# A change to a kernel

A Trainium2 kernel in Tile. Each change is traced through the code before it is run; then its result is given, and at the end why.

## The inputs

From the reference program:

~~~python
D_MODEL = 2048
BATCH = 1
SEQ = 512
DEPTH = 1
CHUNK = 64
Q_BLOCK = 128
EPS = 1e-6
A_HEADS = 8
A_HEAD_DIM = 64
A_V_DIM = 2 * A_HEAD_DIM
A_WIDTH = A_HEADS * A_V_DIM
QK_COLS = A_HEADS * 2 * A_HEAD_DIM
G_GROUPS = 8
G_CHUNK = 128
G_GROUP_DIM = 128
G_WIDTH = G_GROUPS * G_GROUP_DIM
N_BRANCHES = 2
IN_COLS = 2 * QK_COLS + A_WIDTH + 2 * G_WIDTH + N_BRANCHES * D_MODEL
SPLITS = [QK_COLS, 2 * QK_COLS, 2 * QK_COLS + A_WIDTH, 2 * QK_COLS + A_WIDTH + 2 * G_WIDTH]
P_HEADS = 8
P_NKEYS = 128
P_NEXPERTS = P_NKEYS * P_NKEYS
P_KEY_DIM = 256
P_HALF = P_KEY_DIM // 2
P_TOPK = 16
P_TOKEN_BLOCK = 128
kernel_name = "hybrid_diffattn_gmlp_peer_block"
_first_inputs = setup_inputs
_narrow_inputs = setup_inputs
~~~

The reference program's inputs, by name, type and shape:

~~~text
x: float32 [1, 512, 2048]
attn_norm: float32 [1, 2048]
w_in: float32 [1, 2048, 9216]
diff_lambda: float32 [1, 4, 64]
diff_subln: float32 [1, 128]
gmlp_norm: float32 [1, 1024]
gmlp_ws: float32 [1, 8, 128, 128]
gmlp_bs: float32 [1, 8, 128]
w_branch_a: float32 [1, 1024, 2048]
w_branch_b: float32 [1, 1024, 2048]
w_out: float32 [1, 2048, 2048]
ffn_norm: float32 [1, 2048]
peer_wq: float32 [1, 2048, 2048]
peer_subkeys: float32 [1, 2, 128, 128]
peer_u: float32 [1, 16384, 2048]
peer_v: float32 [1, 16384, 2048]
final_norm: float32 [2048]
~~~

## The kernel

This version passes the check below.

~~~python
import math
from contextlib import ExitStack
import concourse.bass as bass
import concourse.tile as tile
from concourse import mybir
from concourse.masks import make_identity
F32 = mybir.dt.float32
BF16 = mybir.dt.bfloat16
F32R = mybir.dt.float32r
I32 = mybir.dt.int32
U32 = mybir.dt.uint32
AF = mybir.ActivationFunctionType
OP = mybir.AluOpType
AX = mybir.AxisListType
PSUM = bass.MemoryType.PSUM
DRAM = bass.MemoryType.DRAM
P = 128
D = 2048
T = 512
NT = T // P
KT = D // P
EPS = 1e-6
HEADS = 8
GROUPS = 8
TOPK = 16
NEXP = 16384
NE = NEXP // P
LAM_INIT = 0.8 - 0.6 * math.exp(0.0)
NEG = -3.0e38
NS = 1
TD = T - NS * P
SLOTS = HEADS * TOPK
VG = 8
GSTEP = 4
GCH = 16
NCH = TD // GCH
EARLY = 3
Q0, K0, V0, Z0, G0 = 0, 8, 16, 24, 40
def hybrid_block(ctx, tc, x, attn_norm, w_in, diff_lambda, diff_subln, gmlp_norm, wsT, gmlp_bs,
                 w_ab, w_out, ffn_norm, w_q, skT, uT, u_emb, v_emb, final_norm, out):
    nc = tc.nc
    mm = nc.tensor.matmul
    const = ctx.enter_context(tc.tile_pool(name="const", bufs=1))
    dram = ctx.enter_context(tc.tile_pool(name="dram", bufs=1, space=DRAM))
    small = ctx.enter_context(tc.tile_pool(name="small", bufs=2))
    ident = const.tile([P, P], F32, name="ident")
    make_identity(nc, ident)
    mhalf = const.tile([P, 1], F32, name="mhalf")
    nc.gpsimd.memset(mhalf, -0.5)
    subln = const.tile([P, 1], F32, name="subln")
    nc.gpsimd.dma_start(subln, diff_subln)
    gmn = const.tile([P, GROUPS], F32, name="gmn")
    nc.gpsimd.dma_start(gmn, gmlp_norm)
    iota_i = const.tile([P, P], I32, name="iota_i")
    nc.gpsimd.iota(iota_i, pattern=[[1, P]], base=0, channel_multiplier=0)
    iota_f = const.tile([P, P], F32, name="iota_f")
    nc.vector.tensor_copy(iota_f, iota_i)
    x1_d = dram.tile([T, D], F32, name="x1_d")
    ga_d = dram.tile([NE, P, TD], F32, name="ga_d")
    g_d = dram.tile([NCH, P, NE, GCH], F32, name="g_d")
    def rsqrt(ss, n, scale, name):
        v = small.tile([P, n], F32, name=name + "v")
        y = small.tile([P, n], F32, name=name + "y")
        t = small.tile([P, n], F32, name=name + "t")
        nc.vector.tensor_scalar(v, ss, scale, EPS, op0=OP.mult, op1=OP.add)
        nc.gpsimd.tensor_tensor(y, v, mhalf.to_broadcast([P, n]), op=OP.pow)
        nc.vector.tensor_mul(t, y, y)
        nc.vector.tensor_mul(t, t, v)
        nc.vector.tensor_scalar(t, t, -0.5, 1.5, op0=OP.mult, op1=OP.add)
        nc.vector.tensor_mul(y, y, t)
        return y
    def split_low(low, full, high):
        nc.vector.tensor_tensor(low, full, high.bitcast(F32), op=OP.subtract)
    def bcast_rows(ap, n):
        return bass.AP(tensor=ap.tensor, offset=ap.offset, ap=[[0, P], [1, n]])
    wp = ctx.enter_context(tc.tile_pool(name="wp", bufs=3))
    main = ExitStack()
    hp = main.enter_context(tc.tile_pool(name="hp", bufs=1, side="right"))
    pp_pool = main.enter_context(tc.tile_pool(name="pp", bufs=3, space=PSUM))
    pt_pool = main.enter_context(tc.tile_pool(name="pt", bufs=2, space=PSUM))
    def pp_tile(name="pp"):
        return pp_pool.tile([P, T], F32, tag="pp", name=name)
    def pt_tile(name="pt"):
        return pt_pool.tile([P, NT, P], F32, tag="pt", name=name)
    def load_split_ap(src, shape):
        raw = wp.tile(shape, F32, tag="raw", name="raw", bufs=4)
        nc.sync.dma_start(raw, src)
        hi = wp.tile(shape, F32R, tag="wh", name="wh")
        nc.scalar.copy(hi, raw)
        lo = wp.tile(shape, F32R, tag="wl", name="wl")
        split_low(lo, raw, hi)
        return hi, lo
    def load_split(src, half):
        return load_split_ap(src[:, 8 * half:8 * half + 8, :], [P, 8, P])
    def mm3(ps, hi, lo, xh, xl, k0, first, last, c0=0):
        for k in range(8):
            mm(ps, hi[:, k, :], xh[:, k0 + k, c0:], start=first and k == 0, stop=False)
            mm(ps, hi[:, k, :], xl[:, k0 + k, c0:], start=False, stop=False)
            mm(ps, lo[:, k, :], xh[:, k0 + k, c0:], start=False, stop=last and k == 7)
    def project(src, xh, xl, name="pp", c0=0):
        ps = pp_tile(name)[:, :T - c0]
        for half in range(2):
            hi, lo = load_split(src, half)
            mm3(ps, hi, lo, xh, xl, 8 * half, half == 0, half == 1, c0)
        return ps
    def transpose4(src):
        pt = pt_tile()
        for j in range(NT):
            nc.tensor.transpose(pt[:, j, :], src[:, j * P:(j + 1) * P], ident)
        return pt
    def norm_rows(pool, src, gain, tag):
        scr = pool.tile([P, D], F32, tag=tag, name="hn")
        ss = small.tile([P, 1], F32, name="ss")
        nc.scalar.activation(scr, src, AF.Square, accum_out=ss)
        r = rsqrt(ss, 1, 1.0 / D, "nr")
        nc.vector.scalar_tensor_tensor(scr, src, r, gain, op0=OP.mult, op1=OP.mult)
        return scr
    def to_columns(hn, tb, xh, xl):
        for q in range(KT // 4):
            pt = transpose4(hn[:, q * 512:(q + 1) * 512])
            sl = (slice(None), slice(4 * q, 4 * q + 4), slice(tb * P, (tb + 1) * P))
            nc.scalar.copy(xh[sl], pt)
            split_low(xl[sl], pt, xh[sl])
    hH = hp.tile([P, KT, T], F32R, tag="hH", name="hH")
    hL = hp.tile([P, KT, T], F32R, tag="hL", name="hL")
    with tc.tile_pool(name="pre", bufs=2) as pre:
        gain = pre.tile([P, D], F32, name="gain", bufs=1)
        nc.gpsimd.dma_start(gain, bcast_rows(attn_norm, D))
        for tb in range(NT):
            xt = pre.tile([P, D], F32, name="xt")
            nc.sync.dma_start(xt, x[tb * P:(tb + 1) * P, :])
            to_columns(norm_rows(pre, xt, gain, "hn"), tb, hH, hL)
    ab = ExitStack()
    abH, abL = [], []
    def branch_tiles(i):
        abp = ab.enter_context(tc.tile_pool(name=f"abp{i}", bufs=1, side="right"))
        abH.append(abp.tile([P, 8, T], F32R, name=f"abH{i}"))
        abL.append(abp.tile([P, 8, T], F32R, name=f"abL{i}"))
    branch_tiles(0)
    with tc.tile_pool(name="att", bufs=2) as att, tc.tile_pool(name="att1", bufs=1) as att1, \
            tc.tile_pool(name="pS", bufs=1, space=PSUM) as pS_pool:
        dist_i = att1.tile([P, T], I32, name="dist_i")
        nc.gpsimd.iota(dist_i, pattern=[[-1, T]], base=T - P, channel_multiplier=1)
        dist = att1.tile([P, T], F32, name="dist")
        nc.vector.tensor_copy(dist, dist_i)
        nc.vector.scalar_tensor_tensor(dist, dist, -1.0, dist, op0=OP.mult, op1=OP.max)
        nc.vector.memset(dist[0:64, T - 64:T], 1.0e30)
        dl = att1.tile([P, 4, 64], F32, name="dl")
        nc.gpsimd.dma_start(dl.rearrange("p a b -> p (a b)"), bcast_rows(diff_lambda, 256))
        lp = att1.tile([P, 2, 64], F32, name="lp")
        nc.vector.tensor_mul(lp, dl[:, 0::2, :], dl[:, 1::2, :])
        ls = att1.tile([P, 2], F32, name="ls")
        nc.vector.tensor_reduce(ls, lp, axis=AX.X, op=OP.add)
        le = att1.tile([P, 2], F32, name="le")
        nc.scalar.activation(le, ls, AF.Exp)
        nlam = att1.tile([P, 1], F32, name="nlam")
        nc.vector.tensor_sub(nlam, le[:, 1:2], le[:, 0:1])
        nc.vector.tensor_scalar(nlam, nlam, LAM_INIT, None, op0=OP.subtract)
        def attention_block(h, qb, qT, kT, vN, po):
            q0 = qb * P
            kv = q0 + P
            slope = 2.0 ** (-(h + 1))
            pS = pS_pool.tile([P, 2, T], F32, tag="pS", name="pS")
            for m in range(2):
                mm(pS[:, m, :kv], qT[m * 64:(m + 1) * 64, q0:kv], kT[m * 64:(m + 1) * 64, :kv],
                   start=True, stop=True)
            s = att.tile([P, 2, T], F32, name="s")
            dsl = dist[:, T - kv:].unsqueeze(1).to_broadcast([P, 2, kv])
            nc.vector.scalar_tensor_tensor(s[:, :, :kv], dsl, -8.0 * slope, pS[:, :, :kv],
                                           op0=OP.mult, op1=OP.add)
            nb = small.tile([P, 2], F32, name="nb")
            nc.vector.tensor_reduce(nb, s[:, :, :kv], axis=AX.X, op=OP.max)
            nc.vector.tensor_scalar(nb, nb, -0.125, None, op0=OP.mult)
            zs = small.tile([P, 2], F32, name="zs")
            for m in range(2):
                nc.scalar.activation(s[:, m, :kv], s[:, m, :kv], AF.Exp, bias=nb[:, m:m + 1],
                                     scale=0.125, accum_out=zs[:, m:m + 1])
            rz = small.tile([P, 2], F32, name="rz")
            nc.vector.reciprocal(rz, zs)
            nc.vector.tensor_mul(rz[:, 1:2], rz[:, 1:2], nlam)
            nc.vector.tensor_scalar(s[:, 1, :kv], s[:, 1, :kv], rz[:, 1:2], None, op0=OP.mult)
            nc.vector.scalar_tensor_tensor(s[:, 0, :kv], s[:, 0, :kv], rz[:, 0:1], s[:, 1, :kv],
                                           op0=OP.mult, op1=OP.add)
            pt = pt_tile("paT")
            for kb in range(qb + 1):
                nc.tensor.transpose(pt[:, kb, :], s[:, 0, kb * P:(kb + 1) * P], ident)
            aT = att.tile([P, NT, P], F32, name="aT")
            nc.scalar.copy(aT[:, :qb + 1, :], pt[:, :qb + 1, :])
            for kb in range(qb + 1):
                mm(po[:, qb, :], aT[:, kb, :], vN[:, kb, :], start=kb == 0, stop=kb == qb)
        for h in range(HEADS):
            heads = []
            for base in (Q0, K0, V0):
                ps = project(w_in[base + h], hH, hL, "qkv")
                t = att.tile([P, T], F32, tag=f"qkv{base}", name=f"qkv{base}")
                nc.scalar.copy(t, ps)
                heads.append(t)
            qT, kT, vT = heads
            vN = att.tile([P, NT, P], F32, name="vN")
            nc.vector.tensor_copy(vN, transpose4(vT))
            po = pS_pool.tile([P, NT, P], F32, tag="po", name="po")
            for qb in range(NT):
                attention_block(h, qb, qT, kT, vN, po)
            o = att.tile([P, NT, P], F32, name="o")
            nc.scalar.copy(o, po)
            sq = att.tile([P, NT, P], F32, name="sq", bufs=1)
            nc.vector.tensor_mul(sq, o, o)
            ms = small.tile([P, NT], F32, name="ms")
            nc.vector.tensor_reduce(ms, sq, axis=AX.X, op=OP.add)
            r = rsqrt(ms, NT, 1.0 / P, "ar")
            nc.vector.tensor_mul(o, o, r.unsqueeze(2).to_broadcast([P, NT, P]))
            pt = transpose4(o.rearrange("p a b -> p (a b)"))
            oT = att.tile([P, T], F32, name="oT")
            nc.vector.tensor_scalar(oT, pt.rearrange("p a b -> p (a b)"), subln, 1.0 - LAM_INIT,
                                    op0=OP.mult, op1=OP.mult)
            nc.scalar.copy(abH[0][:, h, :], oT)
            split_low(abL[0][:, h, :], oT, abH[0][:, h, :])
    branch_tiles(1)
    with tc.tile_pool(name="gm", bufs=2) as gm, tc.tile_pool(name="gm1", bufs=1) as gm1:
        ws = gm1.tile([P, GROUPS, P], F32, name="ws")
        nc.gpsimd.dma_start(ws, wsT)
        nc.gpsimd.affine_select(out=ws, in_=ws, compare_op=OP.is_ge, fill=0.0, base=0,
                                pattern=[[0, GROUPS], [1, P]], channel_multiplier=-1)
        bs = gm1.tile([P, GROUPS, P], F32, name="bs")
        nc.gpsimd.dma_start(bs.rearrange("p a b -> p (a b)"), bcast_rows(gmlp_bs, GROUPS * P))
        vv = gm1.tile([P, NT, GROUPS * P], F32, name="vv")
        for g in range(GROUPS):
            ps = project(w_in[Z0 + 8 + g], hH, hL, "vv")
            t = gm.tile([P, T], F32, tag="zt", name="zt")
            nc.scalar.activation(t, ps, AF.Gelu)
            nc.vector.tensor_copy(vv[:, :, g * P:(g + 1) * P], transpose4(t))
        ss = small.tile([P, NT], F32, name="vss")
        scr = gm1.tile([P, GROUPS * P], BF16, name="vscr")
        for c in range(NT):
            nc.scalar.activation(scr, vv[:, c, :], AF.Square, accum_out=ss[:, c:c + 1])
        r = rsqrt(ss, NT, 1.0 / (GROUPS * P), "gr")
        for c in range(NT):
            nc.vector.tensor_scalar(vv[:, c, :], vv[:, c, :], r[:, c:c + 1], None, op0=OP.mult)
        for g in range(GROUPS):
            ps = project(w_in[Z0 + g], hH, hL, "uu")
            ut = gm.tile([P, T], F32, tag="zt", name="ut")
            nc.scalar.activation(ut, ps, AF.Gelu)
            pt = pt_tile("psv")
            for c in range(NT):
                mm(pt[:, c, :], vv[:, c, g * P:(g + 1) * P], ws[:, g, :], start=True, stop=True)
            ob = gm.tile([P, NT, P], F32, name="ob")
            nc.vector.scalar_tensor_tensor(
                ob, pt, gmn[:, g:g + 1], bs[:, g, :].unsqueeze(1).to_broadcast([P, NT, P]),
                op0=OP.mult, op1=OP.add)
            obf = ob.rearrange("p a b -> p (a b)")
            nc.vector.tensor_mul(obf, obf, ut)
            nc.scalar.copy(abH[1][:, g, :], obf)
            split_low(abL[1][:, g, :], obf, abH[1][:, g, :])
    mid = ExitStack()
    mgp = mid.enter_context(tc.tile_pool(name="mgp", bufs=1))
    mT = mgp.tile([P, KT, T], F32, name="mT")
    with tc.tile_pool(name="gt", bufs=2) as gt:
        for n in range(KT):
            for br in range(2):
                pg = project(w_in[G0 + KT * br + n], hH, hL, "gate")
                sg = gt.tile([P, T], F32, name="sg")
                nc.scalar.activation(sg, pg, AF.Sigmoid)
                hi, lo = load_split(w_ab[n], br)
                pb = pp_tile("branch")
                mm3(pb, hi, lo, abH[br], abL[br], 0, True, True)
                if br == 0:
                    nc.vector.tensor_mul(mT[:, n, :], sg, pb)
                else:
                    nc.vector.tensor_mul(sg, sg, pb)
                    nc.vector.tensor_add(mT[:, n, :], mT[:, n, :], sg)
    ab.close()
    mH = hp.tile([P, KT, T], F32R, tag="hH", name="mH")
    mL = hp.tile([P, KT, T], F32R, tag="hL", name="mL")
    for n in range(KT):
        nc.scalar.copy(mH[:, n, :], mT[:, n, :])
        split_low(mL[:, n, :], mT[:, n, :], mH[:, n, :])
    mid.close()
    sparse = ExitStack()
    spp = sparse.enter_context(tc.tile_pool(name="spp", bufs=1, side="right"))
    with tc.tile_pool(name="res", bufs=1) as res, tc.tile_pool(name="res2", bufs=2) as res2:
        x1 = res.tile([P, NT, D], F32, name="x1")
        nc.sync.dma_start(x1, x.rearrange("(b p) d -> p b d", p=P))
        gain = res.tile([P, D], F32, name="gain2")
        nc.gpsimd.dma_start(gain, bcast_rows(ffn_norm, D))
        for n in range(KT):
            ps = project(w_out[n], mH, mL, "wo")
            t = res2.tile([P, T], F32, name="x1t")
            nc.scalar.copy(t, ps)
            pt = transpose4(t)
            sl = x1[:, :, n * P:(n + 1) * P]
            nc.vector.tensor_add(sl, sl, pt)
        h2H = hp.tile([P, KT, T], F32R, tag="hH", name="h2H")
        h2L = hp.tile([P, KT, T], F32R, tag="hL", name="h2L")
        for tb in range(NT):
            nc.gpsimd.dma_start(x1_d[tb * P:(tb + 1) * P, :], x1[:, tb, :])
            hn = norm_rows(spp if tb == 0 else res2, x1[:, tb, :], gain, f"hn2{tb == 0}")
            if tb == 0:
                h2n = hn
            to_columns(hn, tb, h2H, h2L)
    keep = ctx.enter_context(tc.tile_pool(name="keep", bufs=1))
    gat = ctx.enter_context(tc.tile_pool(name="gat", bufs=2))
    slot_e = keep.tile([P, SLOTS], I32, name="slot_e")
    slot_g = keep.tile([P, SLOTS], F32, name="slot_g")
    slot_a = keep.tile([P, SLOTS], F32, name="slot_a")
    rt = ExitStack()
    rtp = rt.enter_context(tc.tile_pool(name="rtp", bufs=1))
    rt2 = rt.enter_context(tc.tile_pool(name="rt2", bufs=2))
    pg_pool = rt.enter_context(tc.tile_pool(name="pg", bufs=2, space=PSUM))
    sk = rtp.tile([P, 2, P], F32, name="sk")
    nc.gpsimd.dma_start(sk, skT)
    score = [rtp.tile([P, 2 * HEADS, P], F32, name=f"score{tb}") for tb in range(EARLY, NT)]
    def lists(tb):
        k = tb % EARLY
        return (rtp.tile([P, 2 * HEADS, TOPK], F32, tag=f"tv{k}", name=f"tv{tb}"),
                rtp.tile([P, 2 * HEADS, TOPK], U32, tag=f"ti{k}", name=f"ti{tb}"))
    def top16(val, idx, src, scr):
        nc.vector.max(val[:, 0:8], src)
        nc.vector.max_index(idx[:, 0:8], val[:, 0:8], src)
        nc.vector.match_replace(scr, val[:, 0:8], src, NEG)
        nc.vector.max(val[:, 8:16], scr)
        nc.vector.max_index(idx[:, 8:16], val[:, 8:16], scr)
    def top_keys(tb, n, src):
        tv, ti = top[tb]
        scr = rt2.tile([P, P], F32, name="tscr")
        top16(tv[:, n, :], ti[:, n, :], src, scr)
    top = {tb: lists(tb) for tb in range(EARLY)}
    for n in range(2 * HEADS):
        ps = project(w_q[n], h2H, h2L, "wq")
        qt = rt2.tile([P, T], F32, name="qt")
        nc.scalar.copy(qt, ps)
        pt = pt_tile("psc")
        for tb in range(NT):
            mm(pt[:, tb, :], qt[:, tb * P:(tb + 1) * P], sk[:, n % 2, :], start=True, stop=True)
        for tb in range(EARLY, NT):
            nc.scalar.copy(score[tb - EARLY][:, n, :], pt[:, tb, :])
        for tb in range(EARLY):
            top_keys(tb, n, pt[:, tb, :])
    state = {}
    def route(tb):
        if tb >= EARLY:
            top[tb] = lists(tb)
            for n in range(2 * HEADS):
                top_keys(tb, n, score[tb - EARLY][:, n, :])
                yield 1.0
        tv, ti = top[tb]
        cv = rt2.tile([P, HEADS, TOPK], F32, name="cv")
        ci = rt2.tile([P, HEADS, TOPK], U32, name="ci")
        for h in range(HEADS):
            cand = rt2.tile([P, TOPK, TOPK], F32, name="cand", bufs=1)
            nc.vector.tensor_tensor(
                cand, tv[:, 2 * h, :].unsqueeze(2).to_broadcast([P, TOPK, TOPK]),
                tv[:, 2 * h + 1, :].unsqueeze(1).to_broadcast([P, TOPK, TOPK]), op=OP.add)
            scr = rt2.tile([P, TOPK * TOPK], F32, name="cscr", bufs=1)
            top16(cv[:, h, :], ci[:, h, :], cand.rearrange("p a b -> p (a b)"), scr)
            yield 2.0
        gate = slot_g.rearrange("p (h k) -> p h k", h=HEADS) if tb < NS else \
            rt2.tile([P, HEADS, TOPK], F32, name="gate", bufs=1)
        nc.vector.tensor_tensor(gate, cv, cv[:, :, 0:1].to_broadcast([P, HEADS, TOPK]),
                                op=OP.subtract)
        nc.scalar.activation(gate, gate, AF.Exp)
        gs = small.tile([P, HEADS], F32, name="gs")
        nc.vector.tensor_reduce(gs, gate, axis=AX.X, op=OP.add)
        nc.vector.reciprocal(gs, gs)
        nc.vector.tensor_mul(gate, gate, gs.unsqueeze(2).to_broadcast([P, HEADS, TOPK]))
        tif = rt2.tile([P, 2 * HEADS, TOPK], F32, name="tif", bufs=1)
        nc.vector.tensor_copy(tif, ti)
        yield 1.5
        pos = ci.rearrange("p a b -> p (a b)")
        cols = []
        for p in range(2):
            ru = rt2.tile([P, P], U32, name="ru", bufs=1)
            if p == 0:
                nc.vector.tensor_scalar(ru, pos, 4, None, op0=OP.logical_shift_right)
            else:
                nc.vector.tensor_scalar(ru, pos, 15, None, op0=OP.bitwise_and)
            rf = rt2.tile([P, HEADS, TOPK], F32, name="rf", bufs=1)
            nc.vector.tensor_copy(rf.rearrange("p a b -> p (a b)"), ru)
            sel = rt2.tile([P, HEADS, TOPK], F32, name=f"sel{p}", bufs=1)
            for hh in range(0, HEADS, 4):
                hs = slice(hh, hh + 4)
                oh = rt2.tile([P, 4, TOPK, TOPK], F32, name="oh", bufs=1)
                ohf = oh.rearrange("p h k r -> p (h k) r")
                nc.vector.tensor_tensor(
                    ohf, rf[:, hs].rearrange("p h k -> p (h k)").unsqueeze(2).to_broadcast([P, 64, TOPK]),
                    iota_f[:, :TOPK].unsqueeze(1).to_broadcast([P, 64, TOPK]), op=OP.is_equal)
                nc.vector.tensor_tensor(
                    oh, oh, tif[:, 2 * hh + p:2 * hh + 8:2, :].unsqueeze(2).to_broadcast([P, 4, TOPK, TOPK]),
                    op=OP.mult)
                nc.vector.tensor_reduce(sel[:, hs].rearrange("p h k -> p (h k)"), ohf, axis=AX.X, op=OP.add)
                yield 3.4
            cols.append(sel.rearrange("p h k -> p (h k)"))
        if tb < NS:
            ef = rt2.tile([P, SLOTS], F32, name="ef", bufs=1)
            nc.vector.scalar_tensor_tensor(ef, cols[0], float(P), cols[1], op0=OP.mult, op1=OP.add)
            nc.vector.tensor_copy(slot_e, ef)
            state[tb] = True
            return
        pt = pt_tile("prt")
        for j, t in enumerate(cols + [gate.rearrange("p a b -> p (a b)")]):
            nc.tensor.transpose(pt[:, j, :], t, ident)
        idx = rt2.tile([P, 2, P], F32, name="idx")
        nc.vector.tensor_copy(idx, pt[:, 0:2, :])
        rest = rt2.tile([P, P], F32, name="rest", bufs=1)
        nc.scalar.copy(rest, pt[:, 2, :])
        parts = rt2.tile([P, 3, P], F32, name="parts")
        part = rt2.tile([P, P], BF16, name="part", bufs=1)
        for j in range(3):
            nc.vector.tensor_copy(part, rest)
            nc.vector.tensor_copy(parts[:, j, :], part)
            if j < 2:
                nc.vector.tensor_sub(rest, rest, parts[:, j, :])
        yield 2.0
        state[tb] = (idx, parts)
    built = []
    def gate_ones(st, t0):
        idx, parts = st
        hot = []
        for p in range(2):
            o = rt2.tile([P, GSTEP, P], BF16, name=f"o{p}")
            nc.vector.tensor_tensor(
                o, iota_f.unsqueeze(1).to_broadcast([P, GSTEP, P]),
                idx[:, p, t0:t0 + GSTEP].unsqueeze(2).to_broadcast([P, GSTEP, P]), op=OP.is_equal)
            hot.append(o)
        og = []
        for i in range(3):
            o = rt2.tile([P, GSTEP, P], BF16, name=f"og{i}")
            for j in range(GSTEP):
                nc.scalar.mul(o[:, j, :], hot[1][:, j, :], parts[:, i, t0 + j:t0 + j + 1])
            og.append(o)
        return hot[0], og
    def gate_tokens(hot, og, td):
        pg = pg_pool.tile([P, GSTEP, P], F32, name="pgt")
        for j in range(GSTEP):
            for i in range(3):
                mm(pg[:, j, :], og[i][:, j, :], hot[:, j, :], start=i == 0, stop=i == 2)
        if td % GCH == 0:
            built.append(rtp.tile([P, NE, GCH], F32, tag="gs", name="gs", bufs=2))
        at = td % GCH
        nc.scalar.copy(built[-1][:, :, at:at + GSTEP].rearrange("p a t -> p t a"), pg)
        if at + GSTEP == GCH:
            nc.scalar.dma_start(g_d[td // GCH], built[-1])
    def gates():
        held = None
        for td in range(0, TD, GSTEP):
            tb, t0 = NS + td // P, td % P
            while tb not in state:
                yield False
            if held is not None:
                gate_tokens(*held)
            held = (*gate_ones(state[tb], t0), td)
            yield True
        gate_tokens(*held)
        yield True
    def routes():
        for tb in range(NT):
            yield from route(tb)
    paced = mybir.DependencyInfo(mybir.DependencyClass.Sync, mybir.DependencyReason.DATA)
    def spread(i, first, last, total):
        return max(0, min(total, (i + 1 - first) * total // (last - first)))
    def gather(table, s, after):
        g = gat.tile([P, D], F32, tag="gat", name="gat")
        got = nc.gpsimd.indirect_dma_start(
            out=g, out_offset=None, in_=table,
            in_offset=bass.IndirectOffsetOnAxis(ap=slot_e[:, s:s + 1], axis=0))
        tc.add_manual_dep(got.ins, after.ins.name, paced, reason="one row set for each part of the dense products")
        return g
    rgen, ggen = routes(), gates()
    credit, fetched, dotted, rows = 0.0, 0, 0, {}
    for i in range(NE):
        ps = project(uT[i], h2H, h2L, "pa", NS * P)
        ga = rt2.tile([P, TD], F32, name="ga")
        last = nc.scalar.activation(ga, ps, AF.Gelu)
        nc.scalar.dma_start(ga_d[i], ga)
        while dotted < fetched:
            g = rows.pop(dotted)
            nc.vector.scalar_tensor_tensor(g, g, 1.0, h2n, op0=OP.mult, op1=OP.mult,
                                           accum_out=slot_a[:, dotted:dotted + 1])
            dotted += 1
        if 0 in state:
            while fetched < spread(i, 8, NE - 1, SLOTS):
                rows[fetched] = gather(u_emb, fetched, last)
                fetched += 1
        credit += 5.0 if i < 6 else 2.0
        while credit > 0 and rgen is not None:
            cost = next(rgen, None)
            if cost is None:
                rgen = None
            else:
                credit -= cost
        if i >= 16 and (i - 16) % 10 != 9:
            next(ggen, None)
    assert rgen is None and dotted == fetched == SLOTS
    while next(ggen, None) is not None:
        pass
    rt.close()
    sparse.close()
    main.close()
    with tc.tile_pool(name="accp", bufs=1, side="right", reuse_waits="tile") as accp, \
            tc.tile_pool(name="vp", bufs=2, reuse_waits="tile") as vp, \
            tc.tile_pool(name="pv", bufs=6, space=PSUM, reuse_waits="tile") as pv_pool:
        nb = NT - NS
        def load_group(grp):
            es = slice(grp * VG, (grp + 1) * VG)
            ga = vp.tile([P, VG, TD], F32, name="vga")
            nc.sync.dma_start(ga, ga_d[es].rearrange("e p t -> p e t"))
            g = vp.tile([P, NCH, VG, GCH], F32, name="vg")
            nc.sync.dma_start(g, g_d[:, :, es, :].rearrange("c p e t -> p c e t"))
            return ga, g
        def prepare(grp, e):
            ga, g = loaded[grp]
            a = ga[:, e, :]
            av = a.rearrange("p (c t) -> p c t", c=NCH)
            nc.gpsimd.tensor_tensor(av, av, g[:, :, e, :], op=OP.mult)
            aH = vp.tile([P, TD], F32R, tag="aH", name="aH", bufs=2 * VG)
            nc.scalar.copy(aH, a)
            aL = vp.tile([P, TD], F32R, tag="aL", name="aL", bufs=2 * VG)
            split_low(aL, a, aH)
            return aH, aL
        NG = NE // VG
        loaded = {0: load_group(0), 1: load_group(1)}
        ready = {0: [prepare(0, e) for e in range(VG)]}
        acc = accp.tile([P, nb, D], F32, name="acc")
        acc0 = accp.tile([P, D], F32, name="acc0")
        fgain = accp.tile([P, D], F32, name="fgain")
        nc.scalar.activation(slot_a, slot_a, AF.Gelu)
        nc.vector.tensor_mul(slot_a, slot_a, slot_g)
        fetched, added = 0, 0
        for grp in range(NG):
            if 1 <= grp < NG - 1:
                loaded[grp + 1] = load_group(grp + 1)
            As = ready.pop(grp)
            ready[grp + 1] = []
            for q in range(4):
                cs = slice(512 * q, 512 * q + 512)
                pv = [pv_pool.tile([P, 512], F32, name="pvt") for _ in range(nb)]
                for w in range(VG // 2):
                    e0 = (grp * VG + 2 * w) * P
                    hi, lo = load_split_ap(
                        v_emb[e0:e0 + 2 * P, cs].rearrange("(e p) d -> p e d", p=P), [P, 2, 512])
                    for tb in range(nb):
                        ts = slice(tb * P, (tb + 1) * P)
                        for j in range(2):
                            aH, aL = As[2 * w + j]
                            first, last = w == 0 and j == 0, w == VG // 2 - 1 and j == 1
                            mm(pv[tb], aH[:, ts], hi[:, j, :], start=first, stop=False)
                            mm(pv[tb], aH[:, ts], lo[:, j, :], start=False, stop=False)
                            mm(pv[tb], aL[:, ts], hi[:, j, :], start=False, stop=last)
                if grp == 0 and q == 0:
                    nc.scalar.dma_start(acc, x1_d[NS * P:, :].rearrange("(b p) d -> p b d", p=P))
                    nc.scalar.dma_start(acc0, x1_d[:P, :])
                    nc.gpsimd.dma_start(fgain, bcast_rows(final_norm, D))
                for tb in range(nb):
                    last = nc.vector.tensor_add(acc[:, tb, cs], acc[:, tb, cs], pv[tb])
                while added < fetched:
                    g = rows.pop(added)
                    nc.vector.scalar_tensor_tensor(acc0, g, slot_a[:, added:added + 1], acc0,
                                                   op0=OP.mult, op1=OP.add)
                    added += 1
                while fetched < spread(4 * grp + q, 0, 4 * NG - 3, SLOTS):
                    rows[fetched] = gather(v_emb, fetched, last)
                    fetched += 1
                if grp + 1 < NG:
                    for e in (2 * q, 2 * q + 1):
                        ready[grp + 1].append(prepare(grp + 1, e))
        assert added == fetched == SLOTS
        for tb in range(NT):
            src = acc0 if tb < NS else acc[:, tb - NS, :]
            y = norm_rows(vp, src, fgain, "vga")
            nc.sync.dma_start(out[tb * P:(tb + 1) * P, :], y)
_ARGS = ["x", "attn_norm", "w_in", "diff_lambda", "diff_subln", "gmlp_norm", "wsT", "gmlp_bs", "w_ab",
         "w_out", "ffn_norm", "w_q", "skT", "uT", "u_emb", "v_emb", "final_norm"]
def _layout(inputs):
    import numpy as np
    a = {k: np.asarray(v) for k, v in inputs.items()}
    def tiles(w):
        k, n = w.shape
        return w.reshape(k // P, P, n // P, P).transpose(2, 1, 0, 3)
    got = {
        "x": a["x"].reshape(T, D),
        "attn_norm": a["attn_norm"].reshape(1, D),
        "w_in": tiles(a["w_in"][0]),
        "diff_lambda": a["diff_lambda"].reshape(1, 256),
        "diff_subln": a["diff_subln"].reshape(P, 1),
        "gmlp_norm": a["gmlp_norm"].reshape(GROUPS, P).T,
        "wsT": a["gmlp_ws"][0].transpose(2, 0, 1),
        "gmlp_bs": a["gmlp_bs"].reshape(1, GROUPS * P),
        "w_ab": np.concatenate([tiles(a["w_branch_a"][0]), tiles(a["w_branch_b"][0])], axis=2),
        "w_out": tiles(a["w_out"][0]),
        "ffn_norm": a["ffn_norm"].reshape(1, D),
        "w_q": tiles(a["peer_wq"][0]),
        "skT": a["peer_subkeys"][0].transpose(2, 0, 1),
        "uT": a["peer_u"][0].reshape(NE, P, KT, P).transpose(0, 3, 2, 1),
        "u_emb": a["peer_u"][0],
        "v_emb": a["peer_v"][0],
        "final_norm": a["final_norm"].reshape(1, D),
    }
    return {k: np.ascontiguousarray(got[k]) for k in _ARGS}
def kernel(**inputs):
    import concourse.bacc as bacc
    from concourse.bass_utils import run_bass_kernel_spmd
    nc = bacc.Bacc("TRN2", target_bir_lowering=False, num_devices=1)
    arrays, aps = {}, []
    for name, a in _layout(inputs).items():
        arrays[f"in_{name}"] = a
        aps.append(nc.dram_tensor(f"in_{name}", a.shape, mybir.dt.from_np(a.dtype),
                                  kind="ExternalInput").ap())
    out = nc.dram_tensor("out_y", (T, D), F32, kind="ExternalOutput").ap()
    with tile.TileContext(nc) as tc, ExitStack() as ctx:
        hybrid_block(ctx, tc, *aps, out)
    r = run_bass_kernel_spmd(nc, [arrays], core_ids=[0])
    return r.results[0]["out_y"].reshape(1, T, D)
~~~

## The check

Each version is built for the chip and then run in the instruction-level simulator with its race detector on. The run must end, and the outputs must be finite and agree with the reference within bounds. A version can fail by a data race, a semaphore race, a deadlock, NaN or inf, wrong values, a read of memory that it has not written, or a refusal by the build. The simulator fills memory that was never written with NaN and refuses most reads of bytes that still belong to an earlier tile. Tile gives a tile its slot at its first write; tiles of one tag take their slots in the order in which the code first writes them, while other ready work may be reordered; a deadlock over slots is found when the kernel is built. The race detector takes semaphore waits and drains, with what follows from them, as order. Queue order serves between TensorE's matmuls and transposes, except in the row-tile case below; on another engine it does not order a compute instruction's write after an earlier compute instruction's read, whatever the distance. It also counts as data races, when nothing orders them, two engines on one PSUM bank and 32-partition quadrant, reads included; two matmuls from different row tiles of one tiling mode into one bank and quadrant; and two Pool instructions in which different Q7 cores both read or both write the same 16 partitions, the cores being counted from each operand's start partition. A wait on an engine's compute instruction covers its earlier compute instructions. Most reads of SBUF or PSUM bytes last written under another tensor's name are refused, padding included.

## Change 1, to the kernel above

~~~diff
--- before.py
+++ after.py
@@ -464,109 +464,165 @@
             in_offset=bass.IndirectOffsetOnAxis(ap=slot_e[:, s:s + 1], axis=0))
         tc.add_manual_dep(got.ins, after.ins.name, paced, reason="one row set for each part of the dense products")
         return g
+    feed = [(uT[i][:, 8 * half:8 * half + 8, :], [P, 8, P]) for i in range(NE) for half in range(2)]
+    feed += [(v_emb[e0 * P:(e0 + 2) * P, 512 * q:512 * q + 512].rearrange("(e p) d -> p e d", p=P),
+              [P, 2, 512])
+             for g0 in range(0, NE, VG) for q in range(4) for e0 in range(g0, g0 + VG, 2)]
+    raws, halves = [], []
+    def weights(k):
+        while len(raws) < min(k + 7, len(feed)):
+            src, shape = feed[len(raws)]
+            raws.append(wp.tile(shape, F32, tag="raw", name="raw", bufs=4))
+            nc.sync.dma_start(raws[-1], src)
+            if len(halves) < min(k + 3, len(raws)):
+                split_next()
+        while len(halves) < min(k + 3, len(raws)):
+            split_next()
+        return halves[k]
+    def split_next():
+        src, shape = raws[len(halves)], feed[len(halves)][1]
+        hi = wp.tile(shape, F32R, tag="wh", name="wh")
+        nc.scalar.copy(hi, src)
+        lo = wp.tile(shape, F32R, tag="wl", name="wl")
+        split_low(lo, src, hi)
+        halves.append((hi, lo))
     rgen, ggen = routes(), gates()
-    credit, fetched, dotted, rows = 0.0, 0, 0, {}
+    credit, fetched, dotted, rows, last = 0.0, 0, 0, {}, None
+    ordered = ExitStack()
+    ordered.enter_context(tc.manual_schedule())
+    def finish(i, ps):
+        ga = rt2.tile([P, TD], F32, name="ga")
+        got = nc.scalar.activation(ga, ps, AF.Gelu)
+        nc.scalar.dma_start(ga_d[i], ga)
+        return got
+    before = None
     for i in range(NE):
-        ps = project(uT[i], h2H, h2L, "pa", NS * P)
-        ga = rt2.tile([P, TD], F32, name="ga")
-        last = nc.scalar.activation(ga, ps, AF.Gelu)
-        nc.scalar.dma_start(ga_d[i], ga)
-        while dotted < fetched:
-            g = rows.pop(dotted)
-            nc.vector.scalar_tensor_tensor(g, g, 1.0, h2n, op0=OP.mult, op1=OP.mult,
-                                           accum_out=slot_a[:, dotted:dotted + 1])
-            dotted += 1
-        if 0 in state:
-            while fetched < spread(i, 8, NE - 1, SLOTS):
-                rows[fetched] = gather(u_emb, fetched, last)
-                fetched += 1
-        credit += 5.0 if i < 6 else 2.0
-        while credit > 0 and rgen is not None:
-            cost = next(rgen, None)
-            if cost is None:
-                rgen = None
+        ps = pp_tile("pa")[:, :TD]
+        for half in range(2):
+            hi, lo = weights(2 * i + half)
+            mm3(ps, hi, lo, h2H, h2L, 8 * half, half == 0, half == 1, NS * P)
+            if half == 0:
+                if before is not None:
+                    last = finish(*before)
+                if i >= 16:
+                    next(ggen, None)
             else:
-                credit -= cost
-        if i >= 16 and (i - 16) % 10 != 9:
-            next(ggen, None)
-    assert rgen is None and dotted == fetched == SLOTS
-    while next(ggen, None) is not None:
-        pass
+                for s in range(dotted, min(fetched, spread(i - 2, 8, NE - 3, SLOTS))):
+                    g = rows.pop(s)
+                    nc.vector.scalar_tensor_tensor(g, g, 1.0, h2n, op0=OP.mult, op1=OP.mult,
+                                                   accum_out=slot_a[:, s:s + 1])
+                    dotted = s + 1
+                while fetched < spread(i, 8, NE - 3, SLOTS):
+                    rows[fetched] = gather(u_emb, fetched, last)
+                    fetched += 1
+                credit += 5.5 if i < 6 else 2.0
+                while credit > 0 and rgen is not None:
+                    cost = next(rgen, None)
+                    if cost is None:
+                        rgen = None
+                    else:
+                        credit -= cost
+        before = i, ps
+    finish(*before)
+    assert rgen is None and dotted == fetched == SLOTS, (rgen, dotted, fetched)
+    assert next(ggen, None) is None
     rt.close()
     sparse.close()
     main.close()
     with tc.tile_pool(name="accp", bufs=1, side="right", reuse_waits="tile") as accp, \
             tc.tile_pool(name="vp", bufs=2, reuse_waits="tile") as vp, \
             tc.tile_pool(name="pv", bufs=6, space=PSUM, reuse_waits="tile") as pv_pool:
-        nb = NT - NS
-        def load_group(grp):
-            es = slice(grp * VG, (grp + 1) * VG)
-            ga = vp.tile([P, VG, TD], F32, name="vga")
-            nc.sync.dma_start(ga, ga_d[es].rearrange("e p t -> p e t"))
-            g = vp.tile([P, NCH, VG, GCH], F32, name="vg")
-            nc.sync.dma_start(g, g_d[:, :, es, :].rearrange("c p e t -> p c e t"))
-            return ga, g
-        def prepare(grp, e):
-            ga, g = loaded[grp]
-            a = ga[:, e, :]
-            av = a.rearrange("p (c t) -> p c t", c=NCH)
-            nc.gpsimd.tensor_tensor(av, av, g[:, :, e, :], op=OP.mult)
-            aH = vp.tile([P, TD], F32R, tag="aH", name="aH", bufs=2 * VG)
-            nc.scalar.copy(aH, a)
-            aL = vp.tile([P, TD], F32R, tag="aL", name="aL", bufs=2 * VG)
-            split_low(aL, a, aH)
-            return aH, aL
-        NG = NE // VG
-        loaded = {0: load_group(0), 1: load_group(1)}
-        ready = {0: [prepare(0, e) for e in range(VG)]}
+        nb, NG = NT - NS, NE // VG
+        gas, gms, As = {}, {}, {}
+        def load_ga(grp):
+            if grp < NG:
+                gas[grp] = vp.tile([P, VG, TD], F32, name="vga")
+                nc.sync.dma_start(gas[grp], ga_d[grp * VG:(grp + 1) * VG].rearrange("e p t -> p e t"))
+        def load_g(grp):
+            if grp < NG:
+                gms[grp] = vp.tile([P, NCH, VG, GCH], F32, name="vg")
+                nc.sync.dma_start(
+                    gms[grp], g_d[:, :, grp * VG:(grp + 1) * VG, :].rearrange("c p e t -> p c e t"))
+        def gated(grp, e):
+            if grp < NG:
+                av = gas[grp][:, e, :].rearrange("p (c t) -> p c t", c=NCH)
+                nc.gpsimd.tensor_tensor(av, av, gms[grp][:, :, e, :], op=OP.mult)
+        def split_gated(grp, e):
+            if grp < NG:
+                a = gas[grp][:, e, :]
+                aH = vp.tile([P, TD], F32R, tag="aH", name="aH", bufs=2 * VG)
+                nc.scalar.copy(aH, a)
+                aL = vp.tile([P, TD], F32R, tag="aL", name="aL", bufs=2 * VG)
+                split_low(aL, a, aH)
+                As[grp, e] = aH, aL
+        def settle(q, pv):
+            cs = slice(512 * q, 512 * q + 512)
+            for tb in range(nb):
+                got = nc.vector.tensor_add(acc[:, tb, cs], acc[:, tb, cs], pv[tb])
+            return got
+        for grp in range(2):
+            load_ga(grp)
+            load_g(grp)
+        for e in range(VG):
+            gated(0, e)
+            split_gated(0, e)
         acc = accp.tile([P, nb, D], F32, name="acc")
         acc0 = accp.tile([P, D], F32, name="acc0")
         fgain = accp.tile([P, D], F32, name="fgain")
+        nc.scalar.dma_start(acc, x1_d[NS * P:, :].rearrange("(b p) d -> p b d", p=P))
+        nc.scalar.dma_start(acc0, x1_d[:P, :])
+        nc.scalar.dma_start(fgain, bcast_rows(final_norm, D))
         nc.scalar.activation(slot_a, slot_a, AF.Gelu)
         nc.vector.tensor_mul(slot_a, slot_a, slot_g)
-        fetched, added = 0, 0
-        for grp in range(NG):
-            if 1 <= grp < NG - 1:
-                loaded[grp + 1] = load_group(grp + 1)
-            As = ready.pop(grp)
-            ready[grp + 1] = []
-            for q in range(4):
-                cs = slice(512 * q, 512 * q + 512)
-                pv = [pv_pool.tile([P, 512], F32, name="pvt") for _ in range(nb)]
-                for w in range(VG // 2):
-                    e0 = (grp * VG + 2 * w) * P
-                    hi, lo = load_split_ap(
-                        v_emb[e0:e0 + 2 * P, cs].rearrange("(e p) d -> p e d", p=P), [P, 2, 512])
-                    for tb in range(nb):
-                        ts = slice(tb * P, (tb + 1) * P)
-                        for j in range(2):
-                            aH, aL = As[2 * w + j]
-                            first, last = w == 0 and j == 0, w == VG // 2 - 1 and j == 1
-                            mm(pv[tb], aH[:, ts], hi[:, j, :], start=first, stop=False)
-                            mm(pv[tb], aH[:, ts], lo[:, j, :], start=False, stop=False)
-                            mm(pv[tb], aL[:, ts], hi[:, j, :], start=False, stop=last)
-                if grp == 0 and q == 0:
-                    nc.scalar.dma_start(acc, x1_d[NS * P:, :].rearrange("(b p) d -> p b d", p=P))
-                    nc.scalar.dma_start(acc0, x1_d[:P, :])
-                    nc.gpsimd.dma_start(fgain, bcast_rows(final_norm, D))
+        fetched, added, k, before = 0, 0, 2 * NE, None
+        last = nc.vector.tensor_copy(slot_g, slot_a)
+        def add_row():
+            g = rows.pop(added)
+            nc.vector.scalar_tensor_tensor(acc0, g, slot_a[:, added:added + 1], acc0,
+                                           op0=OP.mult, op1=OP.add)
+        units = 4 * NG
+        for u in range(units):
+            grp, q = divmod(u, 4)
+            pv = [pv_pool.tile([P, 512], F32, name="pvt") for _ in range(nb)]
+            for w in range(VG // 2):
+                hi, lo = weights(k)
+                k += 1
                 for tb in range(nb):
-                    last = nc.vector.tensor_add(acc[:, tb, cs], acc[:, tb, cs], pv[tb])
-                while added < fetched:
-                    g = rows.pop(added)
-                    nc.vector.scalar_tensor_tensor(acc0, g, slot_a[:, added:added + 1], acc0,
-                                                   op0=OP.mult, op1=OP.add)
+                    ts = slice(tb * P, (tb + 1) * P)
+                    for j in range(2):
+                        aH, aL = As[grp, 2 * w + j]
+                        opens, ends = w == 0 and j == 0, w == VG // 2 - 1 and j == 1
+                        mm(pv[tb], aH[:, ts], hi[:, j, :], start=opens, stop=False)
+                        mm(pv[tb], aH[:, ts], lo[:, j, :], start=False, stop=False)
+                        mm(pv[tb], aL[:, ts], hi[:, j, :], start=False, stop=ends)
+                if w == 0:
+                    if before is not None:
+                        last = settle(*before)
+                    if q == 0:
+                        load_ga(grp + 2)
+                    if q == 2:
+                        load_g(grp + 2)
+                    gated(grp + 1, 2 * q)
+                    gated(grp + 1, 2 * q + 1)
+                    while fetched < spread(u, 0, units - 4, SLOTS):
+                        rows[fetched] = gather(v_emb, fetched, last)
+                        fetched += 1
+                elif w == 1:
+                    split_gated(grp + 1, 2 * q)
+                    split_gated(grp + 1, 2 * q + 1)
+                elif added < min(fetched, spread(u - 1, 0, units - 4, SLOTS)):
+                    add_row()
                     added += 1
-                while fetched < spread(4 * grp + q, 0, 4 * NG - 3, SLOTS):
-                    rows[fetched] = gather(v_emb, fetched, last)
-                    fetched += 1
-                if grp + 1 < NG:
-                    for e in (2 * q, 2 * q + 1):
-                        ready[grp + 1].append(prepare(grp + 1, e))
-        assert added == fetched == SLOTS
+            before = q, pv
+        while added < SLOTS:
+            add_row()
+            added += 1
+        settle(*before)
         for tb in range(NT):
             src = acc0 if tb < NS else acc[:, tb - NS, :]
             y = norm_rows(vp, src, fgain, "vga")
             nc.sync.dma_start(out[tb * P:(tb + 1) * P, :], y)
+        ordered.close()
 _ARGS = ["x", "attn_norm", "w_in", "diff_lambda", "diff_subln", "gmlp_norm", "wsT", "gmlp_bs", "w_ab",
          "w_out", "ffn_norm", "w_q", "skT", "uT", "u_emb", "v_emb", "final_norm"]
 def _layout(inputs):
~~~

### Trace

1. Hunks in order.
   - `feed`, `weights(k)` and `split_next()` replace `load_split_ap` in the last two phases. They use tags `raw` (bufs=4), `wh` and `wl` (pool bufs=3).
   - `tc.manual_schedule()` is entered before the expert loop and closed after the last output.
   - In the expert loop, `finish` runs half an iteration late, row dots are taken up to `spread(i - 2, ...)`, gathers go up to `spread(i, 8, NE - 3, SLOTS)`, and gates are called once per trip.
   - In the final phase, `load_ga`, `load_g`, `gated`, `split_gated`, `settle` and `add_row` are placed at w = 0, 1, 2, 3 of 64 units. Tags are `vga`, `vg` (2), `aH`, `aL` (16), `pvt` (6) and `gat` (2, unchanged). `fgain` moves to the scalar queue.

2. Generators. Do the counts satisfy the asserts? Route costs are 31.1 for block 0, 33.1 for blocks 1 and 2, and 49.1 for block 3, 146.4 in all. Credit is 33 by i=5 and then 2 per trip, so routing ends near i=62. State 0 exists at i=5, before the first gather at i=8, so `slot_e` is written and `last` is not None. Gates get 112 calls from i=16. They lose about six waiting for block 1 and need 97 yields plus an end, so `assert next(ggen, None) is None` holds. At i=127, `spread(125, 8, 125, 128)` is 128, so `dotted` reaches 128. These close.

3. PSUM. `pp` has three slots, and ps of i-1 is read by `finish` after the first half of i, so two are live. `pvt` has six: unit u opens three, and `settle` of u-1 comes after w=0, before unit u+1 needs those slots. Closed.

4. `vga` and `vg`. `load_ga(grp + 2)` at q=0 reuses the slot of grp. Its last reader is `split_gated(grp, 7)`, emitted at q=3 of grp-1. `aH` with 16 slots holds grp and grp+1, and the slot reused at grp+1 belongs to grp-1, whose matmuls are emitted. Closed.

5. `weights`. At k=0 seven raws are written and splits 0, 1, 2 are interleaved, so raws 3 to 6 are live in four slots. At k=1, raw 7's `nc.sync.dma_start(raws[-1], src)` is emitted before `split_next()` reads raw 3, whose slot it needs. The DMA is on SP and the split on ScalarE and VectorE. If `manual_schedule` keeps one global order, this blocks at once. If it keeps order per engine, SP waits while ScalarE goes on, and there is no cycle, because `wh` slot 0 is freed by the matmuls of k=0. The body of `manual_schedule` is not printed, so this place alone is only a possibility.

6. Row slots in the expert loop. At i=18, `spread` gives 11*128//117 = 12, while dots reach `spread(16)` = 9. Rows 9, 10, 11 are outstanding in two slots. Gather 11 on Pool waits for dot 9, emitted at i=19 on VectorE. Do any VectorE operations before that dot need a later Pool operation? Route, gate and split work use VectorE and ScalarE with no Pool result, so per-engine order leaves no cycle here. A global order would block.

7. Row slots in the final phase: how far do gathers run ahead of `add_row`? Gathers at w=0 reach `spread(u, 0, 60, 128)` = (u+1)*128//60. Within the units, adds occur only in the `elif` at w=2 and w=3, at most two per unit.
   - u=0: gathers 0 and 1; adds none, as `spread(-1)` = 0.
   - u=1: gathers 2 and 3 wait for adds 0 and 1, which come at w=2 and w=3 of u=1. Between them on VectorE stands the split at w=1, which needs `gated` emitted before those gathers on Pool. It passes under per-engine order.
   - In general unit u adds rows 2u-2 and 2u-1.
   - u=6: spread = 7*128//60 = 14. Gather 13 needs add 11, which is in u=6. Still fine.
   - u=7: spread = 8*128//60 = 17. Gathers 14, 15 and 16. Row 16 needs the slot of row 14.
   - Row 14 is added at u=8, w=2, since u=7 adds only 12 and 13.

8. Following u=8 (grp=2, q=0). Pool order: gather 16 (u=7, w=0), then `gated(grp + 1, 2 * q)`, that is `gated(3, 0)`, emitted at w=0 of u=8. The Trainium skill on engine queues states that GpSimdE's is strict FIFO, so `gated(3, 0)` stands behind gather 16. At w=1, `split_gated(3, 0)` runs `nc.scalar.copy(aH, a)`, which reads the product of `gated(3, 0)`, and then `split_low(aL, a, aH)` on VectorE, which reads `aH`. At w=2, `add_row()` for row 14 is emitted on VectorE behind that `split_low`.

9. Does that close a ring? Gather 16 waits for the release of row 14; row 14's only reader is the VectorE add behind `split_low(3, 0)`; that split waits for `gated(3, 0)`; that waits behind gather 16 on Pool. All four links hold whenever each engine keeps the written order, which is what entering `manual_schedule` appears to ask for. Only a scheduler free to lift the VectorE add over the split, or the Pool product over the gather, would escape. The gap does not heal: by u=58 spread is 125 while adds through u=57 reach 114.

10. The remainder. `spread` hits 128 at u=59 and the tail loop adds the last rows, so the sums would be right if the order could be met. `add_row` reads `added` from the enclosing function, so its index is current. In the final phase `last` is a VectorE instruction throughout. `nc.vector.tensor_copy(slot_g, slot_a)` overwrites `slot_g` after its last read in the multiply. No value fault appears.

11. Weighing. Three places ask for a slot before its release is written. The raw ring at k=1 and the dots at i=18 fail only under a global written order; the row ring at u=7 and u=8 forms a cycle even under order per engine. Every other buffer and count closed. The forecast is a deadlock over slots, expected to be found when the kernel is built, unless the unseen scheduling mode still reorders work.

Verdict before the run: it deadlocks (chance of passing: 14 in 100).

### Result

The version deadlocked.

~~~text
DeadlockException: Deadlock detected!
Tile gat_23432 (needed by I-23435, InstDMACopy from kernel.py::462) is waiting for a slot of tag 'gat' (without tag= or offset=, a tile's tag is its name) of pool 'gat' (bufs=2); all of that tag's slots are held by gat_23424, gat_23428.
Tile raw_23592 (needed by I-23593, InstDMACopy from kernel.py::476) is waiting for a slot of tag 'raw' (without tag= or offset=, a tile's tag is its name) of pool 'wp' (bufs=4); all of that tag's slots are held by raw_23468, raw_23493, raw_23521, raw_23560.
If the tiles on a line above must be live at the same time, raise bufs= for their tag or give some of them another tag.
  line 664, in kernel: with tile.TileContext(nc) as tc, ExitStack() as ctx:
~~~

## Trying a fix

Steps 7 to 9 found it: gat_23432 fits gather 16 at u=7; gat_23424 and gat_23428 hold rows 14 and 15. raw_23592 waits on splits stalled behind that ring. A repair must fetch only the two rows a unit adds; more `bufs` cannot, since the gap grows.

~~~diff
--- before.py
+++ after.py
@@ -605,5 +605,5 @@
                     gated(grp + 1, 2 * q)
                     gated(grp + 1, 2 * q + 1)
-                    while fetched < spread(u, 0, units - 4, SLOTS):
+                    while fetched < spread(u, 0, units, SLOTS):
                         rows[fetched] = gather(v_emb, fetched, last)
                         fetched += 1
@@ -611,5 +611,5 @@
                     split_gated(grp + 1, 2 * q)
                     split_gated(grp + 1, 2 * q + 1)
-                elif added < min(fetched, spread(u - 1, 0, units - 4, SLOTS)):
+                elif added < min(fetched, spread(u - 1, 0, units, SLOTS)):
                     add_row()
                     added += 1
~~~

With 64 units, `spread` is 2(u+1): unit u gathers rows 2u and 2u+1 and adds rows 2u-2 and 2u-1 before the next `gated`. Counts through u=6 are unchanged, and they were scheduled. Gathers reach 128 at u=63, and the tail adds the last two rows. No buffer grows. The remaining risk is a race or a later fault that the build stop hid; the regular pattern makes passing likely. Chance of passing: 83 in 100.

The patched version passed the check.

The pass confirms that pacing over 64 units closes the row ring; the version was not run on a chip. It cures the fault: the adds still lag the gathers by one unit, but the lag no longer grows. "a repair must fetch only the two rows" is too strong, and "more `bufs` cannot" too: ten slots would order the old pacing, if they fit. Given up is the four-unit margin: rows 126 and 127 now arrive in the last unit.

## Why change 1 failed

The deciding rule, from the result and the code, is that under `tc.manual_schedule()` each engine keeps the written order. The kernel before the change also wrote a triple (rows 20 to 22 at u=10, with 61 as divisor) ahead of `prepare`, and their adds after it. Nothing held that order: the free scheduler likely moved the products past the gather.

On a chip. The build stops while the instructions are being ordered, so no program exists and nothing reaches a chip.

The trace in hindsight. The right cause was reached. Steps 7 to 9 decided it, and all of them hold.

Steps 5, 6, 9 and 11 left open what `manual_schedule` orders, since its body is not printed. The result settles it: ordering reached u=8, so the raw prefetch at k=1 and the three outstanding rows at i=18 did not block, and a single global order is excluded. The raw tag in the message is downstream of the gather, not the k=1 doubt. The pass of the patched version, which leaves the raw ring and the dots as they were, agrees. Step 11 is short when it counts three places that ask for a slot before its release is written: gathers 2 and 3 at u=1, which step 7 traces, do so already, and so do the gathers of the units after it.

To carry over. When a kernel is put under a manual schedule, walk each engine's written order for every tag. A gather that needs a slot freed by a later add deadlocks if that add stands behind work waiting on an instruction queued after the gather, so compare, at each trip, the rows gathered so far with the adds that do not stand behind such work. The difference must not exceed the slots, whether one trip gathers an extra row or the lag grows over many.
